# A change to a kernel

A Trainium2 kernel in Tile. Each change is traced through the code before it is run; then its result is given, and at the end why.

## The inputs

From the reference program:

~~~python
D_MODEL = 1024
BATCH = 1
SEQ = 512
DEPTH = 2
DEC_BATCH = 1
DEC_SEQ = 256
PAST_LEN = 128
HEAD_DIM = 64
N_ATT_HEADS = 8
D_ATT = N_ATT_HEADS * HEAD_DIM
D_CONV = D_MODEL - D_ATT
D_IN = 3 * D_ATT + 2 * D_CONV
CONV_KERNEL = 31
FFN_CONV_KERNEL = 3
D_FF = 2816
DILATED_PATTERNS = ((128, 1), (512, 4), (2048, 16))
N_BUCKETS = 32
REL_MAX_DIST = 1024
EPS = 1e-6
NEG = -1e30
ATT_SCALE = 1.0 / math.sqrt(HEAD_DIM)
kernel_name = "hybrid_dilated_conformer_encoder"
_drawn_inputs = setup_inputs
def setup_inputs(seed: int = 0) -> dict:
    key = jax.random.key(seed)
    ks = jax.random.split(key, 20)
    f32 = jnp.float32
    nrm = lambda k, shape, s: jax.random.normal(k, shape, f32) * s
    return {
        "x_prompt": nrm(ks[0], (BATCH, SEQ, D_MODEL), 1.0),
        "x_sample": nrm(ks[1], (DEC_BATCH, DEC_SEQ, D_MODEL), 1.0),
        "c_prompt": nrm(ks[2], (BATCH, D_MODEL), 1.0),
        "c_sample": nrm(ks[3], (DEC_BATCH, D_MODEL), 1.0),
        "rel_bias": nrm(ks[4], (N_BUCKETS, N_ATT_HEADS), 0.5),
        "norm1_g": 1.0 + nrm(ks[5], (DEPTH, D_MODEL), 0.05),
        "norm2_g": 1.0 + nrm(ks[6], (DEPTH, D_MODEL), 0.05),
        "w_ada": nrm(ks[7], (DEPTH, D_MODEL, 6 * D_MODEL), 0.5 * D_MODEL ** -0.5),
        "b_ada": nrm(ks[8], (DEPTH, 6 * D_MODEL), 0.02),
        "w_in": nrm(ks[9], (DEPTH, D_MODEL, D_IN), D_MODEL ** -0.5),
        "q_norm_g": 1.0 + nrm(ks[10], (DEPTH, HEAD_DIM), 0.05),
        "k_norm_g": 1.0 + nrm(ks[11], (DEPTH, HEAD_DIM), 0.05),
        "conv_dw_w": nrm(ks[12], (DEPTH, CONV_KERNEL, D_CONV), CONV_KERNEL ** -0.5),
        "conv_dw_b": nrm(ks[13], (DEPTH, D_CONV), 0.02),
        "conv_ln_g": 1.0 + nrm(ks[14], (DEPTH, D_CONV), 0.05),
        "conv_ln_b": nrm(ks[15], (DEPTH, D_CONV), 0.02),
        "w_out": nrm(ks[16], (DEPTH, D_MODEL, D_MODEL), D_MODEL ** -0.5),
        "w_up": nrm(ks[17], (DEPTH, D_MODEL, 2 * D_FF), D_MODEL ** -0.5),
        "ffn_dw_w": nrm(ks[18], (DEPTH, FFN_CONV_KERNEL, D_FF), FFN_CONV_KERNEL ** -0.5),
        "w_down": nrm(ks[19], (DEPTH, D_FF, D_MODEL), D_FF ** -0.5),
    }
def setup_inputs(seed=0):
    import zlib
    import numpy as np
    out = dict(_drawn_inputs(seed))
    spreads = {}
    factors = {'rel_bias': 3.025,
     'norm1_g': 4.844,
     'q_norm_g': 8.0,
     'k_norm_g': 8.0,
     'conv_dw_b': 8.0,
     'conv_ln_g': 4.951,
     'conv_ln_b': 8.0}
    for name, (base, spread) in spreads.items():
        noise = np.random.default_rng([zlib.crc32(name.encode()), seed]).standard_normal(out[name].shape)
        drawn = base * np.exp(spread * noise) if base else spread * noise
        out[name] = __import__('jax').numpy.asarray(drawn.astype(out[name].dtype))
    for name, factor in factors.items():
        out[name] = (out[name] * factor).astype(out[name].dtype)
    return out
~~~

## The kernel

This version passes the check below.

~~~python
import heapq
import math
from contextlib import ExitStack
import numpy as np
import concourse.bass as bass
import concourse.tile as tile
from concourse import mybir
from concourse._compat import with_exitstack
from concourse.masks import make_identity
F32 = mybir.dt.float32
F32R = mybir.dt.float32r
AF = mybir.ActivationFunctionType
ALU = mybir.AluOpType
PSUM = bass.MemoryType.PSUM
P = 128
D = 1024
NT = 768
S0, S1 = 512, 256
GROUPS = ((0, S0), (S0, S1))
L = 2
KD = D // P
HD = 64
NH = 8
DFF = 2816
NF = DFF // P
TAPS = 31
PAD = TAPS // 2
OFF1 = S0 + PAD
UPW = NT + 3 * PAD
ACW = NT + PAD
EPS = 1e-6
BIG = 1e30
CHUNKS = (4, 4, 4, 4, 2, 4)
RAW = 6
ACT = 32
AR = 2
PAIRS = 4
ADA_MIX = (2, 20)
ADA_FFN = (2, 56)
LIVE = 5
TABLES = 3
PTS = 3
AHEAD = 0.3
LATE = 0.5
CONV_SLACK = 0.6
SIDE_SLACK = 2.0
class Times:
    def __init__(self):
        self.free = {}
        self.ready = {}
    def of(self, *aps):
        return max([self.ready.get(a.tensor.name, 0.0) for a in aps] or [0.0])
def _width(a):
    return math.prod(list(a.shape)[1:])
class Engine:
    def __init__(self, times, engine, name):
        self.t, self.e, self.name = times, engine, name
        times.free[name] = 0.0
    def cost(self, op, out, ins, kw):
        n = max(_width(out), max([_width(a) for a in ins] or [0]) if op == "tensor_reduce" else 0)
        space = any(a.space == PSUM for a in ins)
        if self.name == "DVE":
            pointer = sum(_width(a) == 1 for a in ins) > 0 and op in ("scalar_tensor_tensor",)
            rate = 0.55 if op in ("tensor_scalar", "tensor_copy", "tensor_scalar_mul") and not space and n >= 64 else 1.042
            return (n * rate + 150 + 65 * pointer + 85 * ("accum_out" in kw)) / 1e3
        if self.name == "ACT":
            fixed = 160 if space else 200
            return (n * 0.833 + fixed + 80 * (not isinstance(kw.get("scale", 1.0), float)) + 190 * ("accum_out" in kw)) / 1e3
        if self.name == "POOL":
            return 2.4 if kw.get("op") == ALU.pow else (n * 2.15 + 200) / 1e3
        return 0.0
    def __getattr__(self, op):
        f = getattr(self.e, op)
        def call(*args, par=1, **kw):
            named = [kw[k] for k in ("out", "accum_out") if isinstance(kw.get(k), bass.AP)]
            ins = [a for k, a in kw.items() if isinstance(a, bass.AP) and k not in ("out", "accum_out")]
            plain = [a for a in args if isinstance(a, bass.AP)]
            outs = named if "out" in kw else plain[:1] + named
            ins += plain if "out" in kw else plain[1:]
            r = f(*args, **kw)
            t = self.t
            start = max(t.free[self.name], t.free["PE"] if self.name != "PE" else 0.0, t.of(*ins))
            if self.name == "PE":
                if op == "transpose":
                    d, late = 0.109, 0.2
                else:
                    m = args[2] if len(args) > 2 else kw["rhs"]
                    n = _width(m)
                    d = (n * 0.4336 + 7 if m.dtype == F32R else max(n * 1.7, 200)) / 1e3 / par
                    late = 0.2
                t.free["PE"] = start + d
                end = start + d + late
            else:
                end = t.free[self.name] = start + self.cost(op, outs[0], ins, kw)
                end += 0.06
            for o in outs:
                t.ready[o.tensor.name] = end
            return r
        return call
class Queue:
    def __init__(self, times, engine, issue):
        self.t, self.e, self.issue = times, engine, issue
    def dma_start(self, out, in_, **kw):
        r = self.e.dma_start(out=out, in_=in_, **kw)
        t = self.t
        size = _width(out) * 4 * (out.shape[0] / 128) / 4096
        start = max(t.free.get("DMA", 0.0), t.free["PE"], t.of(in_))
        t.free["DMA"] = start + 2.6 * size
        t.ready[out.tensor.name] = start + 1.7 + 3.4 * size
        return r
@with_exitstack
def encoder(ctx: ExitStack, tc: tile.TileContext, xT, cT, rel_bias, onehot, nlog, wada, wadaT, wada_g2, bada,
            norm_g, wada0, w_in, qk_g, conv_w, conv_v, w_out, w_up, ffn_w, w_down, yT):
    nc = tc.nc
    ctx.enter_context(tc.manual_schedule())
    times = Times()
    T, V, S, G = (Engine(times, e, n) for e, n in ((nc.tensor, "PE"), (nc.vector, "DVE"), (nc.scalar, "ACT"), (nc.gpsimd, "POOL")))
    Q, QG = Queue(times, nc.sync, 0), Queue(times, nc.gpsimd, 1)
    pool = lambda name, bufs, **k: ctx.enter_context(tc.tile_pool(name=name, bufs=bufs, **k))
    const = pool("const", 1)
    act = pool("act", ACT)
    wraw = pool("wraw", RAW)
    whl = pool("whl", PAIRS)
    att = pool("att", 4)
    small = pool("small", 6)
    psum = pool("psum", 8, space=PSUM)
    dram = pool("dram", 1, space=bass.MemoryType.DRAM)
    def at(name):
        return act.tile([P, NT], F32R, tag="act", name=name)
    def af(name):
        return act.tile([P, NT], F32, tag="act", name=name)
    def wide(name, w):
        return act.tile([P, w], F32, tag="wide", name=name, bufs=5)
    def bank(name):
        return psum.tile([P, 512], F32, tag="ps", name=name)
    busy = [0]
    def tmp(name, held=True):
        busy[0] += held
        return att.tile([P, 512], F32, tag="sp", name=name, bufs=6)
    def st(name, n):
        return small.tile([P, n], F32, tag=f"s{n}", name=name)
    seq = [0]
    due = []
    done = set()
    demand = {}
    side = {"gen": None}
    conv_bg = {"gen": None}
    beat = [0.0]
    def now():
        return times.free["PE"]
    def when(fn, *aps, late=0.0):
        seq[0] += 1
        heapq.heappush(due, (max(times.of(*aps), now()) + late, seq[0], fn))
    def after(dt, fn):
        when(fn, late=dt)
    def run_due():
        while due and due[0][0] <= now() + AHEAD:
            heapq.heappop(due)[2]()
    def slack(name):
        return times.free[name] - now()
    def conv_step(force=False):
        while conv_bg["gen"] is not None and (force or slack("DVE") < CONV_SLACK):
            r = next(conv_bg["gen"], 0)
            if r == 0:
                conv_bg["gen"] = None
            if r < 2 or force:
                return
    def side_step():
        if side["gen"] is not None and next(side["gen"], 0) == 0:
            side["gen"] = None
    def tick(main=True):
        run_due()
        if main:
            feed()
        conv_step()
        if main and side["gen"] is not None and slack("ACT") < SIDE_SLACK and slack("DVE") < SIDE_SLACK:
            side_step()
    def behind(name, fn, lead=0.6):
        after(max(slack(name) - lead, 0.0), fn)
    def wait(*keys):
        for key in keys:
            while key not in done:
                if key in demand:
                    demand.pop(key)()
                    continue
                if side["gen"] is not None and slack("ACT") < SIDE_SLACK and slack("DVE") < SIDE_SLACK:
                    side_step()
                conv_step()
                if due:
                    t, _, fn = heapq.heappop(due)
                    times.free["PE"] = max(now(), t)
                    fn()
                elif side["gen"] is not None:
                    side_step()
                elif conv_bg["gen"] is not None:
                    conv_step(True)
                elif key not in done:
                    raise RuntimeError(f"nothing left to emit for {key}")
    ident = const.tile([P, P], F32, name="ident")
    make_identity(nc, ident)
    ones = const.tile([P, 1], F32, name="ones")
    V.memset(ones, 1.0)
    mhalf = const.tile([P, 16], F32, name="mhalf")
    V.memset(mhalf, -0.5)
    sel = const.tile([P, 2], F32, name="sel")
    V.memset(sel, 0.0)
    for j in range(4):
        for g in range(2):
            V.tensor_copy(sel[32 * j:32 * j + 32, g:g + 1], ident[32 * j:32 * j + 32, 32 * j + g:32 * j + g + 1])
    def load_const(name, src):
        t = const.tile(list(src.shape), F32, name=name)
        Q.dma_start(t, src)
        return t
    c_sb = load_const("c_sb", cT)
    sc = const.tile([P, KD, 32], F32, name="sc")
    V.memset(sc, 0.0)
    S.activation(sc[:, :, 0:2], c_sb, AF.Silu)
    bada_sb = load_const("bada_sb", bada)
    ng_sb = load_const("ng_sb", norm_g)
    qkg_sb = load_const("qkg_sb", qk_g)
    x = [const.tile([P, NT], F32, name=f"x{j}") for j in range(KD)]
    for j in range(KD):
        Q.dma_start(x[j], xT[:, j, :])
    stream = []
    def ada_items(l, kind, js):
        return [("a", l, kind, j, q) for j in js for q in range(2)]
    def layer_items(l):
        mix = [w_in[l, u] for u in range(20)]
        mix += [w_out[l, u] for u in range(8)]
        ff, u0, f = [], 0, 0
        pend = 0
        for n, nk in enumerate(CHUNKS):
            hold = nk if n == len(CHUNKS) - 1 else 1
            for i in range(nk):
                ff += [w_up[l, 2 * f], w_up[l, 2 * f + 1]]
                f += 1
                if i == hold - 1:
                    ff += [w_down[l, u0 + q] for q in range(pend)]
                    u0 += pend
            pend = nk
        ff += [w_down[l, u0 + q] for q in range(pend)]
        return [("w", a) for a in mix], [("w", a) for a in ff]
    def spread(items, extra, first, last):
        out, n = [], 0
        for i, it in enumerate(items):
            out.append(it)
            while n < len(extra) and i >= first + n * (last - first) / len(extra):
                out.append(extra[n])
                n += 1
        return out
    for l in range(L):
        mix, ff = layer_items(l)
        if l == 0:
            mix = spread(mix, ada_items(0, 2, range(KD // 2)) + ada_items(0, 1, range(KD)), *ADA_MIX)
        if l + 1 < L:
            late = [("d", l + 1, 8 * c + j) for c in (1, 0, 2, 4, 3, 5) for j in range(KD)]
            if l == 0:
                late = [("d", 0, 40 + j) for j in range(KD)] + late
            ff = spread(ff, late, *ADA_FFN)
        stream += mix + ff
    raws = [it[1] if it[0] == "w" else wada[it[3] + KD * (it[2] == 2), it[4]] if it[0] == "a" else wada_g2[it[2] - 40] if it[1] == 0 else wadaT[it[1] - 1, it[2]] for it in stream]
    loaded = []
    state = {"item": 0, "live": 0, "n": 0, "fed": 0.0, "hold": True, "freed": 0}
    ready = []
    def load_ahead(limit=RAW):
        while len(loaded) < len(raws) and len(loaded) - state["freed"] < limit:
            r = wraw.tile([P, 8 * P], F32, tag="raw", name=f"raw{len(loaded)}", bufs=RAW + 1)
            Q.dma_start(r, raws[len(loaded)])
            loaded.append(r)
    mod = [const.tile([P, 48, 2], F32, name=f"mod{l}") for l in range(L)]
    A = [const.tile([P, 2, KD, 2], F32, name=f"A{l}") for l in range(L)]
    opened = {}
    def ada_rows(ps, w, k0):
        for k in range(w.shape[1]):
            c = 32 * ((k0 + k) % 4)
            T.matmul(ps[c:c + 32, :256], sc[:, k0 + k, :], w[:, k, :],
                     start=(k0 + k < 4), stop=(k0 + k >= 4), tile_position=(0, c), par=4)
    def ada_columns(l, kind, j, ps):
        r = small.tile([P, 256], F32, tag="ar", name=f"ar{l}{kind}{j}", bufs=AR)
        S.activation(r, ps[:, :256], AF.Copy)
        def second():
            p2 = bank(f"adb{l}{kind}{j}")
            cols = (8 + j, j) if kind == 0 else (32 + j, 24 + j) if kind == 1 else (16 + 2 * j, 17 + 2 * j)
            for i, c in enumerate(cols):
                T.matmul(p2[:, 2 * i:2 * i + 2], r[:, i * P:(i + 1) * P], sel, start=True, stop=True)
            for i, c in enumerate(cols):
                V.tensor_scalar_add(mod[l][:, c, :], p2[:, 2 * i:2 * i + 2], bada_sb[:, l, c:c + 1])
            if kind < 2:
                V.tensor_scalar(A[l][:, kind, j, :], mod[l][:, cols[0], :], 1.0, ng_sb[:, l, kind, j:j + 1],
                                        op0=ALU.add, op1=ALU.mult)
            done.add(("mod", l, kind, j))
        when(second, r)
    def ada(l, kind, j, q, r):
        if q == 0:
            opened[l, kind, j] = bank(f"ada{l}{kind}{j}")
        ps = opened[l, kind, j]
        ada_rows(ps, r.rearrange("p (k n) -> p k n", k=4), 4 * q)
        if q == 1:
            ada_columns(l, kind, j, ps)
    rows = {}
    def condition_rows():
        for g in range(2):
            t = rows[g] = att.tile([P, 1024], F32, tag="PT", name=f"cr{g}", bufs=3)
            for b in range(2):
                p = bank(f"cr{g}{b}")
                for k in range(4):
                    T.transpose(p[:, k * P:(k + 1) * P], sc[:, 4 * b + k, g:g + 1].to_broadcast([P, P]), ident)
                S.activation(t[:, 512 * b:512 * b + 512], p, AF.Copy)
        rows["out"] = att.tile([P, 1024], F32, tag="PT", name="cro", bufs=3)
    def ada_dots(l, t, r):
        if not rows:
            condition_rows()
        for g in range(2):
            V.tensor_tensor_reduce(out=rows["out"], in0=r, in1=rows[g], op0=ALU.mult, op1=ALU.add, scale=1.0,
                                           scalar=0.0, accum_out=mod[l][:, t, g:g + 1])
        if t % 8 == 7:
            c = t // 8
            m = mod[l][:, 8 * c:8 * c + 8, :]
            V.tensor_tensor(m, m, bada_sb[:, l, 8 * c:8 * c + 8].unsqueeze(2).to_broadcast([P, 8, 2]), op=ALU.add)
            if c in (1, 4):
                h = c // 4
                V.scalar_tensor_tensor(A[l][:, h], m, 1.0, ng_sb[:, l, h].unsqueeze(2).to_broadcast([P, KD, 2]),
                                               op0=ALU.add, op1=ALU.mult)
            if c in (0, 3):
                for j in range(KD):
                    done.add(("mod", l, c // 3, j))
    def consume():
        i = state["item"]
        it = stream[i]
        state["item"] += 1
        load_ahead()
        r = loaded[i]
        state["fed"] = now()
        if it[0] != "w":
            (ada if it[0] == "a" else ada_dots)(*it[1:], r)
            state["freed"] += 1
            load_ahead()
            return
        n = state["n"]
        state["n"] += 1
        state["live"] += 1
        hi = whl.tile([P, 8 * P], F32R, tag="hi", name=f"wh{n}")
        lo = wraw.tile([P, 8 * P], F32R, tag="raw", name=f"wl{n}", bufs=RAW + 1)
        S.activation(hi, r, AF.Copy)
        if n < 3:
            (G if n < 2 else V).tensor_tensor(lo, r, hi.bitcast(F32), op=ALU.subtract)
        else:
            S.activation(lo, r, AF.Copy, scale=-1.0)
            QG.dma_start(out=lo, in_=r, accum_op=ALU.add)
        ready.append((hi, lo))
    def feed():
        if not state["hold"] and state["item"] < len(stream) and now() - state["fed"] >= 1.3:
            if stream[state["item"]][0] == "w":
                go = len(ready) < 2 and state["live"] < PAIRS
            else:
                go = slack("DVE") < 1.0 or not ready
            if go:
                consume()
    def unit():
        while not ready:
            consume()
        return ready.pop(0)
    def release(n=1):
        state["live"] -= n
        state["freed"] += n
        load_ahead()
    def kslices(u):
        return [(u[0][:, k * P:(k + 1) * P], u[1][:, k * P:(k + 1) * P]) for k in range(8)]
    def three(ps, wh, wl, xh, xl, first, last):
        T.matmul(ps, wl, xh, start=first, stop=False)
        T.matmul(ps, wh, xl, start=False, stop=False)
        T.matmul(ps, wh, xh, start=False, stop=last)
    def span(g):
        o, w = GROUPS[g]
        return slice(o, o + w)
    def product(units, xs, name, keys=None):
        out = [[], []]
        for g, (o, w) in enumerate(GROUPS):
            pss = [bank(f"{name}_{i}{g}")[:, :w] for i in range(len(units))]
            n = len(units[0])
            for k in range(n):
                if keys:
                    wait((*keys, k, g))
                for ps, u in zip(pss, units):
                    three(ps, *u[k], xs[k][0][:, span(g)], xs[k][1][:, span(g)], k == 0, k == n - 1)
                    tick()
            out[g] = pss
        return [[out[0][i], out[1][i]] for i in range(len(units))]
    def rowcast(r, n, name):
        p = bank(name)
        for i in range(n):
            T.transpose(p[:, i * P:(i + 1) * P], r[:, i:i + 1].to_broadcast([P, P]), ident)
        return p
    def rstd(p, n, scale, name):
        v = st(name + "v", 16)
        V.tensor_scalar(v[:, :n], p, scale, EPS, op0=ALU.mult, op1=ALU.add)
        r = st(name + "r", 16)
        G.tensor_tensor(r[:, :n], v[:, :n], mhalf[:, :n], op=ALU.pow)
        return r
    def square_sums(l, h, g, hs):
        o, w = GROUPS[g]
        n = w // P
        tag = f"{l}{h}{g}"
        held = {}
        def add(j):
            sq = tmp(f"sq{tag}{j}", False)
            S.activation(sq[:, :w], x[j][:, span(g)], AF.Square)
            when(lambda: gather(j, sq), sq)
        def gather(j, sq):
            if j > 0:
                V.tensor_tensor(sq[:, :w], held["sq"][:, :w], sq[:, :w], op=ALU.add)
            held["sq"] = sq
            if j == KD - 1:
                when(sums, sq, late=LATE)
        def sums():
            p = bank(f"ns{tag}")
            for i in range(n):
                T.matmul(p[:, i:i + 1], held["sq"][:, i * P:(i + 1) * P], ones, start=True, stop=True)
            r = rstd(p[:, :n], n, 1.0 / D, f"n{tag}")
            when(lambda: cast(r), r, late=LATE)
        def cast(r):
            rb = rowcast(r, n, f"nb{tag}")
            when(lambda: tile_of(0, rb), rb)
        def tile_of(j, rb):
            if hs[j] is None:
                hs[j] = (at(f"h{l}{h}_{j}h"), at(f"h{l}{h}_{j}l"))
            wait(("mod", l, h, j))
            modulate(l, h, j, (g,), hs[j], (rb[:, :w],), G)
            if j + 1 < KD:
                behind("DVE", lambda: tile_of(j + 1, rb))
        return add
    def modulate(l, h, j, groups, h2, rb, lo_engine):
        parts = []
        for g, r in zip(groups, rb):
            w = GROUPS[g][1]
            t = tmp(f"t{l}{h}{j}{g}", False)[:, :w]
            V.tensor_tensor(t, x[j][:, span(g)], r, op=ALU.mult)
            V.tensor_scalar(t, t, A[l][:, h, j, g:g + 1], mod[l][:, 24 * h + j, g:g + 1], op0=ALU.mult, op1=ALU.add)
            parts.append((t, h2[0][:, span(g)], h2[1][:, span(g)]))
        for t, hi, lo in parts:
            S.activation(hi, t, AF.Copy)
        for t, hi, lo in parts:
            lo_engine.tensor_tensor(lo, t, hi.bitcast(F32), op=ALU.subtract)
        for g in groups:
            done.add(("h", l, h, j, g))
    def accumulate(l, gate, ot, g, ps):
        V.scalar_tensor_tensor(x[ot][:, span(g)], ps, mod[l][:, gate + ot, g:g + 1], x[ot][:, span(g)],
                                       op0=ALU.mult, op1=ALU.add)
    def part(l, gate, xs, name):
        nk = len(xs)
        for q in range(nk):
            u = kslices(unit())
            for i in range(8 // nk):
                ot = q * (8 // nk) + i
                (ps,) = product([u[i * nk:(i + 1) * nk]], xs, f"{name}_{ot}")
                for g in range(2):
                    accumulate(l, gate, ot, g, ps[g])
            release()
    def last_part(l, gate, xs, name, nxt, need=None):
        us = []
        for g, (o, w) in enumerate(GROUPS):
            if need:
                wait((need, g))
            add = nxt and square_sums(*nxt[:2], g, nxt[2])
            for ot in range(KD):
                if g == 0 and ot % 2 == 0:
                    us.append(kslices(unit()))
                ps = bank(f"{name}_{ot}{g}")[:, :w]
                for k in range(4):
                    three(ps, *us[ot // 2][4 * (ot % 2) + k], xs[k - 4][0][:, span(g)], xs[k - 4][1][:, span(g)], k == 0, k == 3)
                    tick()
                accumulate(l, gate, ot, g, ps)
                if nxt:
                    when(lambda add=add, ot=ot: add(ot), x[ot])
                else:
                    Q.dma_start(yT[:, ot, span(g)], x[ot][:, span(g)])
                if g == 1 and ot % 2:
                    release()
    def setup():
        c = {}
        c["qkg"] = qkg_sb
        c["cw"] = load_const("cw_sb", conv_w)
        c["cv"] = load_const("cv_sb", conv_v)
        c["fw"] = load_const("fw_sb", ffn_w)
        qs = const.tile([P, L], F32, name="qs_sb")
        V.tensor_scalar_mul(qs, c["qkg"][:, :, 0], -1.0 / math.sqrt(HD))
        c["qs"] = qs
        return c
    bt = dram.tile([NH, 1024], F32, name="bt")
    def bias_by_distance():
        rb_sb = const.tile([32, NH], F32, name="rb_sb")
        Q.dma_start(rb_sb, rel_bias)
        for b in range(2):
            oh = af(f"oh{b}")
            nl = af(f"nl{b}")
            Q.dma_start(oh[:32, :512], onehot[:, b * 512:(b + 1) * 512])
            Q.dma_start(nl[:NH, :512], nlog[:, b * 512:(b + 1) * 512])
            def half(b=b, oh=oh, nl=nl):
                p = bank(f"bt{b}")
                T.matmul(p[:NH, :], rb_sb, oh[:32, :512], start=True, stop=True)
                V.scalar_tensor_tensor(nl[:NH, :512], p[:NH, :], -1.0, nl[:NH, :512], op0=ALU.mult, op1=ALU.add)
                Q.dma_start(bt[:, b * 512:(b + 1) * 512], nl[:NH, :512])
            after(12.0 + b, half)
    tables = []
    def bias_table(l, h):
        t = att.tile([P, 896], F32, tag="G", name=f"G{l}_{h}", bufs=3)
        a = bt[h:h + 1, :]
        Q.dma_start(t, bass.AP(tensor=a.tensor, offset=a.offset, ap=[[1, P], [1, 896]]))
        tables.append(t)
    def backward(a):
        (ps, pn), (fs, fn) = a.ap
        return bass.AP(tensor=a.tensor, offset=a.offset + fs * (fn - 1), ap=[[ps, pn], [-fs, fn]])
    def mixer(l, K, hs, nxt):
        cat = [None] * KD
        up = [None] * 4
        acc = [None] * 4
        qT = [None] * 4
        kT = [None] * 4
        vt = [None] * 4
        key = ("h", l, 0)
        def gate_tile(i, pv, pg):
            up[i] = wide(f"up{l}_{i}", UPW)
            G.memset(up[i][:, 0:PAD], 0.0)
            G.memset(up[i][:, PAD + S0:OFF1 + PAD], 0.0)
            G.memset(up[i][:, UPW - PAD:UPW], 0.0)
            for g, (o, w) in enumerate(GROUPS):
                sg = tmp(f"sg{l}{i}{g}", False)
                S.activation(sg[:, :w], pg[g], AF.Sigmoid)
                o2 = PAD + (OFF1 if g else 0)
                V.tensor_tensor(up[i][:, o2:o2 + w], pv[g], sg[:, :w], op=ALU.mult)
            done.add(("up", i))
        def conv_taps():
            for i in range(4):
                while ("up", i) not in done:
                    yield 1
                a = acc[i] = wide(f"acc{l}_{i}", ACW)
                V.tensor_scalar(a, up[i][:, 0:ACW], K["cw"][:, l, i, 0:1], K["cv"][:, l, 0, i:i + 1],
                                        op0=ALU.mult, op1=ALU.add)
                yield 2
                for t in range(1, TAPS):
                    V.scalar_tensor_tensor(a, up[i][:, t:t + ACW], K["cw"][:, l, i, t:t + 1], a,
                                           op0=ALU.mult, op1=ALU.add)
                    yield 2
                when(lambda i=i: mean(i), a, late=LATE)
        mu = st(f"mu{l}", 16)
        def mean(i):
            p = bank(f"lm{l}{i}")
            for c in range(6):
                o = c * P if c < 4 else OFF1 + (c - 4) * P
                T.matmul(p[:, c:c + 1], acc[i][:, o:o + P], ones, start=True, stop=True)
            if i == 0:
                V.tensor_scalar_mul(mu[:, :6], p[:, :6], 1.0 / 512)
            else:
                V.scalar_tensor_tensor(mu[:, :6], p[:, :6], 1.0 / 512, mu[:, :6], op0=ALU.mult, op1=ALU.add)
            if i == 3:
                when(lambda: centre(0), mu, late=LATE)
        def centre(g):
            o, w = GROUPS[g]
            o2 = OFF1 if g else 0
            n = w // P
            mb = rowcast(mu[:, 4 * g:4 * g + n], n, f"lb{l}{g}")
            sq = []
            def one(i):
                if i < 4:
                    z = acc[i][:, o2:o2 + w]
                    V.tensor_tensor(z, z, mb[:, :w], op=ALU.subtract)
                    sq.append(tmp(f"ls{l}{g}{i}", False))
                    S.activation(sq[i][:, :w], z, AF.Square)
                if i > 1:
                    V.tensor_tensor(sq[i - 1][:, :w], sq[i - 2][:, :w], sq[i - 1][:, :w], op=ALU.add)
                if i < 4:
                    behind("DVE", lambda: one(i + 1))
                else:
                    when(lambda: variance(g, sq[3]), sq[3], late=LATE)
            one(0)
        def variance(g, sq):
            o, w = GROUPS[g]
            n = w // P
            p2 = bank(f"lv{l}{g}")
            for a in range(n):
                T.matmul(p2[:, a:a + 1], sq[:, a * P:(a + 1) * P], ones, start=True, stop=True)
            r = rstd(p2[:, :n], n, 1.0 / 512, f"lr{l}{g}")
            if g == 0:
                after(0.1, lambda: centre(1))
            when(lambda: scale_shift(g, r), r, late=LATE)
        def scale_shift(g, r):
            if ("att", 3) not in done or g == 1 and ("conv", 0) not in done:
                after(0.8, lambda: scale_shift(g, r))
                return
            o, w = GROUPS[g]
            o2 = OFF1 if g else 0
            rb = rowcast(r, w // P, f"lrb{l}{g}")
            zs = [a[:, o2:o2 + w] for a in acc]
            def one(i):
                if i < 4:
                    if cat[4 + i] is None:
                        cat[4 + i] = (at(f"cch{l}{i}"), at(f"ccl{l}{i}"))
                    z = zs[i]
                    V.tensor_tensor(z, z, rb[:, :w], op=ALU.mult)
                    S.activation(z, z, AF.Silu, scale=K["cv"][:, l, 1, i:i + 1], bias=K["cv"][:, l, 2, i:i + 1])
                    S.activation(cat[4 + i][0][:, span(g)], z, AF.Copy)
                if i > 0:
                    hi, lo = cat[3 + i]
                    V.tensor_tensor(lo[:, span(g)], zs[i - 1], hi[:, span(g)].bitcast(F32), op=ALU.subtract)
                if i < 4:
                    behind("DVE", lambda: one(i + 1))
                else:
                    done.add(("conv", g))
            one(0)
        def tokens(hh, name, evacuate):
            us = [unit() for _ in range(2)]
            us = [(a.rearrange("p (k n) -> p k n", k=4), b.rearrange("p (k n) -> p k n", k=4)) for a, b in us]
            for pr in range(3):
                ps = bank(f"{name}{l}{hh}{pr}")
                for a in range(2):
                    sl = slice((2 * pr + a) * P, (2 * pr + a + 1) * P)
                    for k in range(KD):
                        three(ps[:, a * 256:(a + 1) * 256], hs[k][0][:, sl], hs[k][1][:, sl],
                              us[k // 4][0][:, k % 4, :], us[k // 4][1][:, k % 4, :], k == 0, k == KD - 1)
                        tick()
                evacuate(pr, ps)
            release(2)
        def values(hh):
            for hp in (2 * hh, 2 * hh + 1):
                vt[hp] = af(f"v{l}_{hp}")
            def evacuate(pr, ps):
                for i in range(2):
                    S.activation(vt[2 * hh + i][:, pr * 256:(pr + 1) * 256].rearrange("p (a n) -> p a n", a=2),
                                         ps.rearrange("p (a n) -> p a n", a=2)[:, :, i * P:(i + 1) * P], AF.Copy)
            tokens(hh, "v", evacuate)
            done.add(("v", hh))
        def qk(hh, t):
            dst = (qT, kT)[t]
            for hp in (2 * hh, 2 * hh + 1):
                dst[hp] = af(f"{'qk'[t]}T{l}_{hp}")
            gain = K["qs"][:, l:l + 1] if t == 0 else K["qkg"][:, l, 1:2]
            def evacuate(pr, ps):
                tag = f"{l}{t}{hh}{pr}"
                heads = lambda a: a.rearrange("p (a d) -> p a d", d=HD)
                sq = tmp(f"hq{tag}")
                S.activation(sq, ps, AF.Square)
                def moments():
                    ss = st(f"hs{tag}", 16)
                    V.tensor_reduce(out=ss[:, :8], in_=heads(sq), op=ALU.add, axis=mybir.AxisListType.X)
                    busy[0] -= 1
                    r = rstd(ss[:, :8], 8, 1.0 / HD, f"hr{tag}")
                    when(lambda: scale(r), r)
                def scale(r):
                    qn = tmp(f"hn{tag}")
                    V.tensor_tensor(heads(qn), heads(ps), r[:, :8].unsqueeze(2).to_broadcast([P, 8, HD]), op=ALU.mult)
                    when(lambda: turn(qn), qn, late=LATE)
                def turn(qn):
                    pt = bank(f"hb{tag}")
                    for a in range(2):
                        for i in range(2):
                            T.transpose(pt[:, i * 256 + a * P:i * 256 + (a + 1) * P],
                                                qn[:, a * 256 + i * P:a * 256 + (i + 1) * P], ident)
                    busy[0] -= 1
                    for i in range(2):
                        S.activation(dst[2 * hh + i][:, pr * 256:(pr + 1) * 256],
                                             pt[:, i * 256:(i + 1) * 256], AF.Copy, scale=gain)
                    if pr == 2:
                        done.add(("qk"[t], hh))
                when(moments, sq)
            tokens(hh, "qk"[t], evacuate)
        def attention():
            steps = [(hp, g, qh, qi) for hp in range(4) for g, (o, w) in enumerate(GROUPS) for qh in range(w // 256)
                     for qi in range(2)]
            live = [0]
            pts = {}
            split = {}
            for n in range(TABLES):
                bias_table(l, n)
            base = len(tables) - TABLES
            last = {}
            for n, (hp, g, qh, qi) in enumerate(steps):
                last[hp] = n
            def part_of(hp, t):
                x = (qT, kT)[t][hp]
                hi, lo = (at(f"{'qk'[t]}{c}{l}_{hp}") for c in "hl")
                S.activation(hi, x, AF.Copy)
                V.tensor_tensor(lo, x, hi.bitcast(F32), op=ALU.subtract)
                split[hp, t] = (hi, lo)
            def start(n):
                hp, g, qh, qi = steps[n]
                o, w = GROUPS[g]
                i = 2 * qh + qi
                nk = w // P
                tag = f"{l}{hp}{g}{i}"
                (q_hi, q_lo), (k_hi, k_lo) = split[hp, 0], split[hp, 1]
                banks = [bank(f"s{tag}{s}") for s in range(2)]
                for m, (q, k) in enumerate(((q_lo, k_hi), (q_hi, k_lo), (q_hi, k_hi))):
                    for s in range(2):
                        T.matmul(banks[s][:, :w], q[64 * s:64 * s + 64, o + i * P:o + (i + 1) * P],
                                 k[64 * s:64 * s + 64, o:o + w], start=(m == 0), stop=(m == 2), par=1.35)
                for s in range(2):
                    live[0] += 1
                    one(n, s, banks[s])
                tick(False)
            def one(n, s, ps):
                hp, g, qh, qi = steps[n]
                o, w = GROUPS[g]
                i = 2 * qh + qi
                nk = w // P
                tag = f"{l}{hp}{g}{i}{s}"
                hold = {}
                nm = st(f"nm{tag}", 1)
                den = small.tile([P, 1], F32, tag="den", name=f"den{tag}")
                def soft():
                    sp = hold["sp"] = tmp(f"sp{tag}")
                    G = tables[base + 2 * hp + s]
                    c0 = 384 - P * i
                    V.tensor_tensor_reduce(out=sp[:, :w], in0=ps[:, :w], in1=backward(G[:, 896 - c0 - w:896 - c0]),
                                                   op0=ALU.add, op1=ALU.min, scale=1.0, scalar=3e38, accum_out=nm)
                    S.activation(sp[:, :w], sp[:, :w], AF.Exp, scale=-1.0, bias=nm, accum_out=den)
                    if last[hp] == n and 2 * hp + s + TABLES < NH:
                        bias_table(l, 2 * hp + s + TABLES)
                    when(normal, den)
                def normal():
                    sp = hold["sp"]
                    V.reciprocal(den, den)
                    S.activation(sp[:, :w], sp[:, :w], AF.Copy, scale=den)
                    when(turn, sp, late=LATE)
                def turn():
                    sp = hold["sp"]
                    busy[0] -= 1
                    if qi == 0:
                        pts[hp, g, qh, s] = att.tile([P, 4, 256], F32, tag="PT", name=f"PT{tag}", bufs=PTS)
                    PT = pts[hp, g, qh, s]
                    pt = bank(f"tp{tag}")
                    for kt in range(nk):
                        T.transpose(pt[:, kt * P:(kt + 1) * P], sp[:, kt * P:(kt + 1) * P], ident)
                    S.activation(PT[:, :nk, qi * P:(qi + 1) * P], pt[:, :w].rearrange("p (k q) -> p k q", k=nk), AF.Copy)
                    live[0] -= 1
                    if s == 1 and qi == 1:
                        when(values_, PT, pts[hp, g, qh, 0], late=LATE)
                def values_():
                    po = bank(f"o{tag}")
                    for kt in range(nk):
                        for s_ in range(2):
                            T.matmul(po[64 * s_:64 * s_ + 64, :256],
                                             vt[hp][:, o + kt * P:o + (kt + 1) * P][:, HD * s_:HD * s_ + HD],
                                             pts[hp, g, qh, s_][:, kt, :], start=(kt == 0), stop=(kt == nk - 1), skip_group_check=True, par=2)
                    if cat[hp] is None:
                        cat[hp] = (at(f"cah{l}{hp}"), at(f"cal{l}{hp}"))
                    hi, lo = cat[hp]
                    sl = slice(o + qh * 256, o + (qh + 1) * 256)
                    S.activation(hi[:, sl], po[:, :256], AF.Copy)
                    V.tensor_tensor(lo[:, sl], po[:, :256], hi[:, sl].bitcast(F32), op=ALU.subtract)
                    if g == 1:
                        done.add(("att", hp))
                when(soft, ps)
            made = set()
            for n, (hp, g, qh, qi) in enumerate(steps):
                for t in range(2):
                    while ("qk"[t], hp // 2) not in done:
                        yield 1
                    if (hp, t) not in made:
                        made.add((hp, t))
                        part_of(hp, t)
                        yield 1
                while ("v", (hp - 1) // 2 if hp else 0) not in done or live[0] + 2 > LIVE or busy[0] > 3:
                    yield 1
                start(n)
                yield 1
        for k in list(done):
            if k[0] in ("up", "q", "k", "v", "att", "conv"):
                done.discard(k)
        conv_bg["gen"] = conv_taps()
        if l == 0:
            us = [kslices(ready.pop(0)) for _ in range(3)]
            ada_first(1)
            r = [[bank(f"c0_{i}{g}")[:, :w] for g, (o, w) in enumerate(GROUPS)] for i in range(3)]
            for k in range(KD):
                if k + 2 < KD:
                    ada_first(k + 2)
                else:
                    state["hold"] = False
                if k + 1 < KD:
                    after(0.0, lambda k=k: first_tile(k + 1, rb0))
                wait((*key, k, 1))
                for i in range(3):
                    for g, (o, w) in enumerate(GROUPS):
                        three(r[i][g], *us[i][k], hs[k][0][:, span(g)], hs[k][1][:, span(g)], k == 0, k == KD - 1)
                        tick()
            release(3)
            gate_tile(0, r[0], r[1])
            pv = r[2]
            (pg,) = product([kslices(unit())], hs, f"c{l}_1")
            release()
            gate_tile(1, pv, pg)
            after(4.0, bias_by_distance)
        else:
            us = [kslices(unit()) for _ in range(2)]
            r = product(us, hs, f"c{l}_0", key)
            release(2)
            gate_tile(0, *r)
        for i in range(2 - l, 4):
            (pv,) = product([kslices(unit())], hs, f"cv{l}_{i}")
            release()
            (pg,) = product([kslices(unit())], hs, f"cg{l}_{i}")
            release()
            gate_tile(i, pv, pg)
        values(0)
        qk(0, 0)
        qk(0, 1)
        side["gen"] = attention()
        qk(1, 0)
        qk(1, 1)
        values(1)
        wait(("att", 0), ("att", 1))
        part(l, 16, cat[0:2], f"pa{l}")
        wait(("att", 2), ("att", 3))
        part(l, 16, cat[2:4], f"pb{l}")
        wait(("conv", 0))
        last_part(l, 16, cat, f"pc{l}", nxt, "conv")
    def ffn(l, K, hs, nxt):
        key = ("h", l, 1)
        def hidden(f, ua, ug):
            gc = af(f"gc{l}_{f}")
            hi, lo = at(f"hh{l}_{f}"), at(f"hl{l}_{f}")
            for g, (o, w) in enumerate(GROUPS):
                z = gc[:, o:o + w]
                w0, w1, w2 = (K["fw"][:, l, f, t:t + 1] for t in range(3))
                S.activation(z, ug[g], AF.Copy, scale=w1)
                V.scalar_tensor_tensor(z[:, 1:], ug[g][:, :w - 1], w0, z[:, 1:], op0=ALU.mult, op1=ALU.add)
                V.scalar_tensor_tensor(z[:, :w - 1], ug[g][:, 1:], w2, z[:, :w - 1], op0=ALU.mult, op1=ALU.add)
                S.activation(z, z, AF.Gelu_apprx_tanh)
                V.tensor_tensor(z, ua[g], z, op=ALU.mult)
            S.activation(hi, gc, AF.Copy)
            G.tensor_tensor(lo, gc, hi.bitcast(F32), op=ALU.subtract)
            return hi, lo
        f = 0
        pend = []
        for n, nk in enumerate(CHUNKS):
            hold = nk if n == len(CHUNKS) - 1 else 1
            hid = []
            for i in range(nk):
                if f == 0:
                    us = [kslices(unit()) for _ in range(2)]
                    a, g = product(us, hs, f"u{l}_{f}", key)
                    release(2)
                else:
                    (a,) = product([kslices(unit())], hs, f"a{l}_{f}")
                    release()
                    (g,) = product([kslices(unit())], hs, f"g{l}_{f}")
                    release()
                hid.append(hidden(f, a, g))
                f += 1
                if i == hold - 1 and pend:
                    part(l, 40, pend, f"pd{l}_{n}")
            pend = hid
        last_part(l, 40, pend, f"pe{l}", nxt)
    first = []
    def load_first(n):
        while len(first) < min(KD, n):
            j = len(first)
            parts = []
            for q, (k0, k1) in enumerate(((0, 3), (3, 6), (6, 8))):
                t = af(f"ad0{j}{q}").rearrange("p (k n) -> p k n", k=3)
                Q.dma_start(t[:, :k1 - k0, :], wada0[j, k0:k1].rearrange("k p n -> p k n"))
                parts.append((t[:, :k1 - k0, :], k0))
            first.append(parts)
    def ada_first(j):
        load_first(j + 5)
        ps = bank(f"ada00{j}")
        for t, k0 in first[j]:
            ada_rows(ps, t, k0)
        ada_columns(0, 0, j, ps)
    load_first(1)
    load_ahead(3)
    load_first(5)
    load_ahead(5)
    hs = [None] * KD
    def first_norm():
        sq = None
        for j in range(KD):
            t = af(f"sq{j}")
            S.activation(t, x[j], AF.Square)
            if sq is not None:
                V.tensor_tensor(t, sq, t, op=ALU.add)
            sq = t
        p = bank("ns00")
        for i in range(6):
            T.matmul(p[:, i:i + 1], sq[:, i * P:(i + 1) * P], ones, start=True, stop=True)
        r = rstd(p[:, :6], 6, 1.0 / D, "n00")
        ada_first(0)
        rb = af("rb0")
        for g, (o, w) in enumerate(GROUPS):
            pb = rowcast(r[:, 4 * g:4 * g + w // P], w // P, f"nb00{g}")
            V.tensor_copy(rb[:, span(g)], pb[:, :w])
        return rb
    def first_tile(j, rb):
        wait(("mod", 0, 0, j))
        hs[j] = (at(f"h00_{j}h"), at(f"h00_{j}l"))
        modulate(0, 0, j, range(2), hs[j], [rb[:, span(g)] for g in range(2)], V)
    rb0 = first_norm()
    consume()
    first_tile(0, rb0)
    for _ in range(2):
        consume()
    K = setup()
    for l in range(L):
        h2 = [None] * KD
        mixer(l, K, hs, (l, 1, h2))
        h3 = [None] * KD
        ffn(l, K, h2, (l + 1, 0, h3) if l + 1 < L else None)
        hs = h3
def _bucket(rel):
    n = -rel
    half = 16
    ret = (n < 0).astype(np.int32) * half
    n = np.abs(n)
    max_exact = half // 2
    large = max_exact + (np.log(np.maximum(n, 1) / max_exact) / np.log(1024 / max_exact)
                         * (half - max_exact)).astype(np.int32)
    large = np.minimum(large, half - 1)
    return (ret + np.where(n < max_exact, n, large)).astype(np.int32)
def _distance_constants():
    d = 511 - np.arange(1024)
    onehot = np.zeros((32, 1024), np.float32)
    onehot[_bucket(d), np.arange(1024)] = 1.0
    count = np.zeros(1024, np.int64)
    for window, dil in ((128, 1), (512, 4), (2048, 16)):
        count += (d % dil == 0) & (np.abs(d) <= (window // (2 * dil)) * dil)
    nlog = np.where(count > 0, -np.log(np.maximum(count, 1)), BIG).astype(np.float32)
    return onehot, np.ascontiguousarray(np.broadcast_to(nlog, (NH, 1024)))
def _tiles(w, nk, nn):
    l, k, n = w.shape
    w = w.reshape(l, k // (P * nk), nk, P, n // nn, nn)
    return np.ascontiguousarray(w.transpose(0, 4, 1, 3, 2, 5)).reshape(l, n // nn, k // (P * nk), P, nk * nn)
def _parts(w, chunks):
    out, k0 = [], 0
    for nk in chunks:
        no = 8 // nk
        c = w[:, k0 * P:(k0 + nk) * P].reshape(L, nk, P, nk, no, P)
        out.append(c.transpose(0, 3, 2, 4, 1, 5).reshape(L, nk, P, 8 * P))
        k0 += nk
    return np.ascontiguousarray(np.concatenate(out, 1))
def _layout(i):
    f = {k: np.asarray(v) for k, v in i.items()}
    xs = np.concatenate([f["x_prompt"][0], f["x_sample"][0]], 0)
    cs = np.concatenate([f["c_prompt"], f["c_sample"]], 0)
    onehot, nlog = _distance_constants()
    col = lambda a: np.ascontiguousarray(np.moveaxis(a.reshape(*a.shape[:-1], -1, P), -1, 0))
    ca = np.ascontiguousarray
    w_in = f["w_in"]
    feat = _tiles(w_in, 8, P)[:, :, 0]
    tok = _tiles(w_in[:, :, :1536], 4, 256)
    half = lambda t, hh: [tok[:, 2 * t + hh, q] for q in range(2)]
    order = [feat[:, 12 + i + 4 * s] for i in range(4) for s in range(2)]
    order += half(2, 0) + half(0, 0) + half(1, 0) + half(0, 1) + half(1, 1) + half(2, 1)
    w_up = _tiles(f["w_up"], 8, P).reshape(L, 2, NF, P, 8 * P).transpose(0, 2, 1, 3, 4).reshape(L, 2 * NF, P, 8 * P)
    wa = f["w_ada"].reshape(L, 2, 4, P, 6, KD, P)
    wa = wa[0]
    wg = wa[:, :, :, 2].reshape(2, 4, P, KD // 2, 2, P).transpose(3, 0, 2, 1, 4, 5)
    ws = [np.stack([wa[:, :, :, a], wa[:, :, :, b]], 4).transpose(3, 0, 2, 1, 4, 5) for a, b in ((1, 0), (4, 3))]
    wa0 = ws[0].transpose(0, 1, 3, 2, 4, 5).reshape(KD, KD, P, 256)
    wa = np.concatenate([ws[1], wg]).reshape(KD + KD // 2, 2, P, 8 * P)
    return {
        "xT": ca(xs.T.reshape(KD, P, NT).transpose(1, 0, 2)),
        "cT": ca(cs.T.reshape(KD, P, 2).transpose(1, 0, 2)),
        "rel_bias": ca(f["rel_bias"]),
        "onehot": onehot,
        "nlog": nlog,
        "wada": ca(wa),
        "wadaT": ca(f["w_ada"][1:].reshape(L - 1, D, 48, P).transpose(0, 2, 3, 1)),
        "wada_g2": ca(f["w_ada"][0, :, 5 * D:].reshape(D, KD, P).transpose(1, 2, 0)),
        "bada": col(f["b_ada"]),
        "norm_g": col(np.stack([f["norm1_g"], f["norm2_g"]], 1)),
        "wada0": ca(wa0),
        "w_in": np.stack(order, 1),
        "qk_g": ca(np.stack([np.concatenate([f[n], f[n]], 1) for n in ("q_norm_g", "k_norm_g")], 1).transpose(2, 0, 1)),
        "conv_w": ca(f["conv_dw_w"].reshape(L, TAPS, 4, P).transpose(3, 0, 2, 1)),
        "conv_v": col(np.stack([f["conv_dw_b"], f["conv_ln_g"], f["conv_ln_b"]], 1)),
        "w_out": _parts(f["w_out"], (2, 2, 4)),
        "w_up": w_up,
        "ffn_w": ca(f["ffn_dw_w"].reshape(L, 3, NF, P).transpose(3, 0, 2, 1)),
        "w_down": _parts(f["w_down"], CHUNKS),
    }
def kernel(**inputs):
    import concourse.bacc as bacc
    from concourse.bass_utils import run_bass_kernel_spmd
    nc = bacc.Bacc("TRN2", target_bir_lowering=False, num_devices=1, dynamic_dma_scratch_size=1024)
    arrays, args = {}, []
    for name, a in _layout(inputs).items():
        arrays[f"in_{name}"] = a
        args.append(nc.dram_tensor(f"in_{name}", a.shape, mybir.dt.from_np(a.dtype), kind="ExternalInput").ap())
    args.append(nc.dram_tensor("out_y", (P, KD, NT), F32, kind="ExternalOutput").ap())
    with tile.TileContext(nc) as tc:
        encoder(tc, *args)
    r = run_bass_kernel_spmd(nc, [arrays], core_ids=[0])
    y = r.results[0]["out_y"].transpose(2, 1, 0).reshape(NT, D)
    return y[None, :S0].copy(), y[None, S0:].copy()
~~~

## The check

Each version is built for the chip and then run in the instruction-level simulator with its race detector on. The run must end, and the outputs must be finite and agree with the reference within bounds. A version can fail by a data race, a semaphore race, a deadlock, NaN or inf, wrong values, a read of memory that it has not written, or a refusal by the build. The simulator fills memory that was never written with NaN and refuses most reads of bytes that still belong to an earlier tile. Tile gives a tile its slot at its first write; tiles of one tag take their slots in the order in which the code first writes them, while other ready work may be reordered; a deadlock over slots is found when the kernel is built. The race detector takes semaphore waits and drains, with what follows from them, as order. Queue order serves between TensorE's matmuls and transposes, except in the row-tile case below; on another engine it does not order a compute instruction's write after an earlier compute instruction's read, whatever the distance. It also counts as data races, when nothing orders them, two engines on one PSUM bank and 32-partition quadrant, reads included; two matmuls from different row tiles of one tiling mode into one bank and quadrant; and two Pool instructions in which different Q7 cores both read or both write the same 16 partitions, the cores being counted from each operand's start partition. A wait on an engine's compute instruction covers its earlier compute instructions. Most reads of SBUF or PSUM bytes last written under another tensor's name are refused, padding included.

## Change 1, to the kernel above

~~~diff
--- before.py
+++ after.py
@@ -37,6 +37,7 @@
 PAIRS = 4
 ADA_MIX = (2, 20)
 ADA_FFN = (2, 56)
+MIX = (0, 1, 2, 3, 8, 9, 10, 11, 12, 13, 4, 5, 14, 15, 16, 17, 6, 7, 18, 19)
 LIVE = 5
 TABLES = 3
 PTS = 3
@@ -44,6 +45,7 @@
 LATE = 0.5
 CONV_SLACK = 0.6
 SIDE_SLACK = 2.0
+DIRECT = 2.0
 class Times:
     def __init__(self):
         self.free = {}
@@ -225,7 +227,7 @@
     def ada_items(l, kind, js):
         return [("a", l, kind, j, q) for j in js for q in range(2)]
     def layer_items(l):
-        mix = [w_in[l, u] for u in range(20)]
+        mix = [w_in[l, u] for u in MIX]
         mix += [w_out[l, u] for u in range(8)]
         ff, u0, f = [], 0, 0
         pend = 0
@@ -342,7 +344,7 @@
         hi = whl.tile([P, 8 * P], F32R, tag="hi", name=f"wh{n}")
         lo = wraw.tile([P, 8 * P], F32R, tag="raw", name=f"wl{n}", bufs=RAW + 1)
         S.activation(hi, r, AF.Copy)
-        if n < 3:
+        if n < 3 or not ready and slack("DVE") < DIRECT:
             (G if n < 2 else V).tensor_tensor(lo, r, hi.bitcast(F32), op=ALU.subtract)
         else:
             S.activation(lo, r, AF.Copy, scale=-1.0)
@@ -352,8 +354,11 @@
         if not state["hold"] and state["item"] < len(stream) and now() - state["fed"] >= 1.3:
             if stream[state["item"]][0] == "w":
                 go = len(ready) < 2 and state["live"] < PAIRS
+            elif stream[state["item"]][0] == "d":
+                go = slack("DVE") < 1.0 or not ready
             else:
-                go = slack("DVE") < 1.0 or not ready
+                load_ahead()
+                go = not ready or state["item"] < len(loaded) and times.of(loaded[state["item"]]) <= now()
             if go:
                 consume()
     def unit():
@@ -795,18 +800,22 @@
             r = product(us, hs, f"c{l}_0", key)
             release(2)
             gate_tile(0, *r)
-        for i in range(2 - l, 4):
+        def conv_in(i):
             (pv,) = product([kslices(unit())], hs, f"cv{l}_{i}")
             release()
             (pg,) = product([kslices(unit())], hs, f"cg{l}_{i}")
             release()
             gate_tile(i, pv, pg)
+        if l:
+            conv_in(1)
         values(0)
         qk(0, 0)
         qk(0, 1)
         side["gen"] = attention()
+        conv_in(2)
         qk(1, 0)
         qk(1, 1)
+        conv_in(3)
         values(1)
         wait(("att", 0), ("att", 1))
         part(l, 16, cat[0:2], f"pa{l}")
~~~

### Trace

1. The diff, in order.
 - `MIX` permutes the twenty `w_in[l, u]` loads.
 - `DIRECT = 2.0` is new.
 - `consume` takes the subtract path for `lo` when `not ready and slack("DVE") < DIRECT`; tags `hi` and `raw`.
 - `feed` keeps the old rule for "d" items. For "a" items it calls `load_ahead()` and goes when `ready` is empty or the raw load is modelled as landed; tags `raw`, `ar`, `ps`.
 - `mixer` moves conv tile 2 behind the start of `attention()` and conv tile 3 behind `qk(1, 1)`; tags `wide`, `ps`, `sp`, `act`, and the emission time of `values(1)`.

2. Does the weight order match its consumers? `order` holds conv pairs 0-7, then v0 (8,9), q0 (10,11), k0 (12,13), q1 (14,15), k1 (16,17), v1 (18,19). Layer 0 takes units 0,1,2 and then 3. Layer 1 takes 0,1, and `conv_in(1)` takes 2,3. Next come 8,9 / 10,11 / 12,13, then 4,5 for `conv_in(2)`, 14-17, 6,7 for `conv_in(3)`, and 18,19. `MIX` lists exactly that, so no product gets a wrong weight.

3. The direct `lo`. `V.tensor_tensor(lo, r, hi.bitcast(F32), op=ALU.subtract)` is the form already used at n == 2, with three SBUF operands starting at partition 0. It writes `lo` wholly before `ready.append`. The moved work is legal on VectorE.

4. The raw slots. `load_ahead` keeps `len(loaded) - freed <= 6` against 7 slots, the seventh covering `r` and `lo` together during conversion. The extra call changes only when a load is issued. `state["item"] < len(loaded)` guards the index.

5. Tag `wide`, five slots. While `conv_taps` works on index c, `acc` 0..c and at most `up` c..3 are live: (c+1)+(4-c)=5. A late `up2` or `up3` only lowers this, and `while ("up", i) not in done: yield 1` keeps a tap from reading an absent tile. `conv_step` returns on that 1, so it does not spin.

6. PSUM during `conv_in(3)`: pv 2, pg 2, one open ada bank (layer 0), scores 2, one transient: 8 of 8. `soft` is queued on `ps` and fires at the next tick or so, so the score banks turn over. Tight, but no ninth holder is apparent.

7. `values_` reads `vt[hp]`. Who assigns it before the moved point? `values(0)` sets `vt[0]`, `vt[1]`; `values(1)` sets `vt[2]`, `vt[3]`, from an initial `vt = [None] * 4`. The gate in `attention` is `("v", (hp - 1) // 2 if hp else 0)`: hp 0 gives 0, hp 1 gives 0, hp 2 gives 0, hp 3 gives 1. So pair 2 may start with only v0 done, although `values_` for pair 2 reads `vt[2]`. Nothing else in `values_` checks ("v", 1). Only emission time separates the two.

8. The old margin. `qk(1, 1)` was followed at once by `values(1)`, which binds `vt[2]` immediately and fills columns 0:512 by its second evacuation. Main PE work from the attention start was about 34 us for q1 and k1 (each 144 matmuls of 256 columns at 118 ns, 17 us), plus 11.5 us.

9. The new margin. One conv unit is 24 x 347 ns = 8.3 us, so each `conv_in` is 16.7 us. Main PE work before `values(1)` binds `vt[2]` is now 16.7 + 17 + 17 + 16.7 = 67 us. q1 and k1 are finished at about 51 us plus a few for the last turn, so pair 2's q/k gates open near the start of `conv_in(3)`.

10. How fast are pairs 0 and 1? By the kernel's own costs, ACT per 512-wide head is 0.82 (Exp) + 0.71 (scale) + 0.59 (PT copy), 2.1 us. A pair has 8 such heads and 4 narrow ones at 1.47, plus splits and outputs: about 26 us of ACT. PE spends about 14 us per pair on attention. Weight conversions and q/k evacuations take about 0.4 us of ACT per main PE microsecond. With ACT as the limit a pair needs about 35 us of clock, of which 21 is main PE work. Two pairs end near 42-46 us of main work, before k1 is complete.

11. Do `LIVE` and `busy` slow this enough? `live[0] + 2 > LIVE` lets four or five heads be in flight. A chain of score, Exp, scale and transpose is roughly 7-10 us with queues, giving a step every 4-5 us, near the ACT rate. To be safe, pair 2's second step would have to turn after 67 + 11.5 us of main work, about 34 us of main work per pair, which means ACT substantially idle. The old order needed only about 19.5. The estimate of 21 fits the old pass and misses the new need.

12. Trip through the failure. In `conv_in(3)`, `tick` calls `side_step`. Pair 2 passes q1, k1 and ("v", 0), and `start(12)` and `start(13)` run. After `turn` with s == 1 and qi == 1, `when(values_, ...)` fires some 10 us of clock later, perhaps 6 us of main work, while `conv_in(3)` is likely still being emitted. `vt[hp][:, o + kt * P:...]` then subscripts `None`, and the kernel cannot be built. If it fires slightly later, `vt[2]` exists but its columns are unwritten.

13. Remaining places. `act` at pair 2's split: hs 16, `vt[1]` 1, q/k 4, split 4, cat 4 = 29 of 32. `sg` in `gate_tile` is one transient `sp` slot beside at most five. `bias_table` in layer 0 is emitted after 51 us of PE work against the 17 us delay of `bias_by_distance`, so `bt` is written first.

14. Weighing. The order, tags and operands hold. The one exposed access is `vt[2]` in `values_`, whose gate names v0 while the writer has moved 33 us later. The timing is an estimate, so a pass remains possible if attention runs much slower than modelled. The likelier forecast is a failure while the kernel is built, with an unwritten read as the near variant.

Verdict before the run: the build refuses it (chance of passing: 36 in 100).

### Result

The version deadlocked.

~~~text
DeadlockException: Deadlock detected!
Tile PT12101_11489 (needed by I-11493, InstActivation from kernel.py::82) is waiting for a slot of tag 'PT' of pool 'att' (bufs=3); all of that tag's slots are held by PT12020_11312, PT12021_11340, PT12100_11484.
Tile raw199_11588 (needed by I-11589, InstDMACopy from kernel.py::106) is waiting for a slot of tag 'raw' of pool 'wraw' (bufs=7); all of that tag's slots are held by raw196_11088, raw197_11251, raw198_11586, wl112_10946, wl113_11099, wl114_11270, wl115_11289.
If the tiles on a line above must be live at the same time, raise bufs= for their tag or give some of them another tag.
  line 999, in kernel: with tile.TileContext(nc) as tc:
~~~

## Trying a fix

The first line names layer 1, pair 2. `PT12101` (group 1, step 0, head 1) needs a fourth slot, while `PT12020`, `PT12021` and `PT12100` hold all three. The first two are last read in `values_`, which waits for the modelled end of their second copy plus `LATE`. `turn` of a narrow group-1 head waits only for its own `sp`, so with ScalarE behind it can be emitted first. Nothing counts `PT` slots. The likely trigger is the moved `conv_in(2)` and `conv_in(3)`, which put pair 2 beside `values(1)`. The `raw199` line is likely a consequence: `wl112` and `wl113` await stalled matmuls of `values(1)`. A repair must open `PT` tiles in order and only into free slots. The gate of steps 7 and 12 also needs `hp // 2`, since `vt[2]` is otherwise unguarded.

~~~diff
--- before.py
+++ after.py
@@ -675,4 +675,5 @@
             pts = {}
             split = {}
+            used = [0]
             for n in range(TABLES):
                 bias_table(l, n)
@@ -728,4 +729,8 @@
                     when(turn, sp, late=LATE)
                 def turn():
+                    k = n - qi + s
+                    if k > len(pts) - qi or k - used[0] >= PTS:
+                        after(LATE, turn)
+                        return
                     sp = hold["sp"]
                     busy[0] -= 1
@@ -741,4 +746,5 @@
                         when(values_, PT, pts[hp, g, qh, 0], late=LATE)
                 def values_():
+                    used[0] += 2
                     po = bank(f"o{tag}")
                     for kt in range(nk):
@@ -765,5 +771,5 @@
                         part_of(hp, t)
                         yield 1
-                while ("v", (hp - 1) // 2 if hp else 0) not in done or live[0] + 2 > LIVE or busy[0] > 3:
+                while ("v", hp // 2) not in done or live[0] + 2 > LIVE or busy[0] > 3:
                     yield 1
                 start(n)
~~~

`len(pts)` counts opened tiles and `used` those already read, so a fourth `PT` is never written before an earlier `values_` is emitted; a head's second step waits for its tile. `LATE` exceeds `AHEAD`, so `run_due` cannot spin. The `v` gate ensures `vt` is fully written. The new risk is timing: deferred heads keep `sp` tiles longer, and pairs 2 and 3 may overlap `centre`, which takes up to three of six slots. A pass is likelier than not. Chance of passing: 66 in 100.

The patched version passed the check.

The run confirms that the patched version builds and agrees with the reference; it was not run on a chip. By the code, the slot count in `turn` keeps a fourth `PT` write behind an earlier `values_`. The gate `("v", hp // 2)` adds more order than needed: scores of pair 2, which read no `vt`, lose their overlap with `values(1)`. No run tested either hunk alone, and the gate, which starts pair 2 only after `values(1)`, may have removed this deadlock by itself. The sentence that a repair "must open `PT` tiles in order and only into free slots" is too strong: the message also offers a larger `bufs`, which was not tried.

## Why change 1 failed

A tile slot returns only after its last reader, so that reader has to be emitted before the allocation that exceeds `bufs`, or be able to run without it. In `turn` the bound comes from `bufs=PTS`, while the reader is `values_`, queued by modelled time. The passing kernel had the same lines; only its emission times protected them.

On a chip. The build stops while the instructions are being ordered, so no program exists and nothing reaches a chip.

The trace in hindsight. Step 13, "Remaining places", counts `act` and `sp` and times `bias_table`, but not tag `PT`. No step asked what holds the fourth `PT` tile back. `PTS = 3`, two tiles per `(hp, g, qh)` and up to five heads in flight would have shown that only the clock separates a turn from the earlier `values_`.

Step 12 quoted `when(values_, ...)` but followed only `vt[hp]`. Its "subscripts `None`" did not happen: the message comes from the ordering of instructions, after emission.

The weak gate in step 7 is real in the code, and the patched version closes it with `("v", hp // 2) not in done`. Whether it would have failed by itself was not run.

Steps 9 to 11 compare whole-phase averages, which cannot order two neighbouring callbacks. Step 14's "The one exposed access" was false, and so was its claim that the tags hold, since the slot order of `PT` was exposed too. The verdict was right that the version fails while it is built, but it expected a refusal over `vt[2]`, and the failure was a deadlock over `PT`.

To carry over. When a change shifts when a clock-driven background generator emits its work, list each tag that its callbacks allocate. Check that the code's fixed order or a count keeps the first write that exceeds `bufs` behind the reader that frees a slot, or that this reader can run without that write. A modelled time alone ensures neither.
